# A change to a kernel

A Trainium2 kernel in Tile. Each change is traced through the code before it is run; then its result is given, and at the end why.

## The inputs

From the reference program:

~~~python
D_MODEL = 1024
BATCH = 1
SEQ = 256
DEPTH = 1
DEC_BATCH = 1
DEC_SEQ = 1024
PAST_LEN = 128
MIX_WIDTH = D_MODEL
MLA_WIDTH = MIX_WIDTH // 2
NA_WIDTH = MIX_WIDTH - MLA_WIDTH
MLA_HEADS = 8
MLA_V_DIM = MLA_WIDTH // MLA_HEADS
MLA_NOPE_DIM = 64
MLA_ROPE_DIM = 32
MLA_QK_DIM = MLA_NOPE_DIM + MLA_ROPE_DIM
Q_LORA_RANK = 384
KV_LORA_RANK = 256
ROPE_THETA = 10000.0
Q_BLOCK = 128
NA_HEADS = 8
NA_HEAD_DIM = NA_WIDTH // NA_HEADS
GRID_W = 64
NA_KH = 8
NA_KW = 16
IN_COLS = Q_LORA_RANK + KV_LORA_RANK + MLA_ROPE_DIM + 3 * NA_WIDTH
D_FF = int(math.ceil(8 * D_MODEL / 3 / 256)) * 256
EPS = 1e-6
NEG_INF = -1e30
kernel_name = "hymba_mla_natten_encoder"
_drawn_inputs = setup_inputs
def setup_inputs(seed: int = 0) -> dict:
    key = jax.random.key(seed)
    ks = jax.random.split(key, 20)
    f32 = jnp.float32
    def w(k, shape, fan_in):
        return jax.random.normal(k, shape, f32) * (fan_in ** -0.5)
    def gain(k, shape):
        return 1.0 + 0.05 * jax.random.normal(k, shape, f32)
    L = DEPTH
    return {
        "x_prompt": jax.random.normal(ks[0], (BATCH, SEQ, D_MODEL), f32),
        "x_sample": jax.random.normal(ks[1], (DEC_BATCH, DEC_SEQ, D_MODEL), f32),
        "attn_norm_g": gain(ks[2], (L, D_MODEL)),
        "w_in": w(ks[3], (L, D_MODEL, IN_COLS), D_MODEL),
        "q_norm_g": gain(ks[4], (L, Q_LORA_RANK)),
        "kv_norm_g": gain(ks[5], (L, KV_LORA_RANK)),
        "w_uq": w(ks[6], (L, Q_LORA_RANK, MLA_HEADS * MLA_QK_DIM), Q_LORA_RANK),
        "w_ukv": w(ks[7], (L, KV_LORA_RANK, MLA_HEADS * (MLA_NOPE_DIM + MLA_V_DIM)), KV_LORA_RANK),
        "na_rpb": 0.1 * jax.random.normal(ks[8], (L, NA_HEADS, 2 * NA_KH - 1, 2 * NA_KW - 1), f32),
        "mla_out_g": gain(ks[9], (L, MLA_WIDTH)),
        "na_out_g": gain(ks[10], (L, NA_WIDTH)),
        "w_o": w(ks[11], (L, MIX_WIDTH, D_MODEL), MIX_WIDTH),
        "ffn_norm_g": gain(ks[12], (L, D_MODEL)),
        "w_gate": w(ks[13], (L, D_MODEL, D_FF), D_MODEL),
        "w_up": w(ks[14], (L, D_MODEL, D_FF), D_MODEL),
        "w_down": w(ks[15], (L, D_FF, D_MODEL), D_FF),
        "final_norm_g": gain(ks[16], (D_MODEL,)),
    }
def setup_inputs(seed=0):
    import zlib
    import numpy as np
    out = dict(_drawn_inputs(seed))
    spreads = {}
    factors = {}
    for name, (base, spread) in spreads.items():
        noise = np.random.default_rng([zlib.crc32(name.encode()), seed]).standard_normal(out[name].shape)
        drawn = base * np.exp(spread * noise) if base else spread * noise
        out[name] = __import__('jax').numpy.asarray(drawn.astype(out[name].dtype))
    for name, factor in factors.items():
        out[name] = (out[name] * factor).astype(out[name].dtype)
    return out
~~~

## The kernel

This version passes the check below. Parts that the changes do not touch are left out, as marked.

~~~python
import math
from contextlib import ExitStack
import numpy as np
import concourse.bass as bass
import concourse.tile as tile
from concourse import mybir
from concourse.masks import make_identity
from concourse._compat import with_exitstack
F32 = mybir.dt.float32
F32R = mybir.dt.float32r
AF = mybir.ActivationFunctionType
ALU = mybir.AluOpType
AX = mybir.AxisListType
PSUM = bass.MemoryType.PSUM
P = 128
D = 1024
NTOK_P, NTOK_S = 256, 1024
NTOK = NTOK_P + NTOK_S
NT = NTOK // P
KC = D // P
QR, KVR, RD = 384, 256, 32
CW = QR + KVR + RD
HEADS = 8
PAIRS = HEADS // 2
DH = 64
DFF = 2816
NF = DFF // P
EPS = 1e-6
NEG = -1e30
QSCALE = 96 ** -0.5
NSCALE = 0.125
CHUNKS = ((0, 256), (256, 512), (768, 512))
@with_exitstack
def encoder_trunk(ctx: ExitStack, tc: tile.TileContext, x_tm, x_T, g_attn, w_c, w_v, w_qk,
                  g_q, g_kv, w_qn, w_qr, w_k, w_uv, rpb_s, rpb_p, g_mix, w_o, g_ffn,
                  w_gate, w_up, w_down, g_fin, cos_k, sin_k, m_int, m_edge,
                  m_prompt, y):
    nc = tc.nc
    cT_d = tc.dram_tile([2, 5, P, NTOK], F32R, name="cT_d")
    kr_d = tc.dram_tile([2, RD, NTOK], F32R, name="kr_d")
# ... lines 41 to 46 stand in the diff
    xm_d = [tc.dram_tile([P, D], F32, name=f"xm_d{t}") for t in range(NT)]
    def pool(name, bufs=1, side=None, space=None):
        kw = {"reuse_waits": "tile"}
        if side:
            kw["side"] = side
        if space:
            kw["space"] = space
        return tc.alloc_tile_pool(name=name, bufs=bufs, **kw)
    def load(out, in_):
        nc.sync.dma_start(out=out, in_=in_)
    def store(out, in_):
        nc.scalar.dma_start(out=out, in_=in_)
    def store_p(out, in_):
# ... lines 60 to 65 stand in the diff
    ctx.enter_context(tc.manual_schedule(engines={mybir.EngineType.SP}))
    ident = const.tile([P, P], F32, name="ident")
    make_identity(nc, ident)
    ones = const.tile([P, P], F32, name="ones")
# ... lines 70 to 77 stand in the diff
                                op0=ALU.mult, op1=ALU.add)
        nc.gpsimd.tensor_tensor(out=out, in0=out, in1=mhalf[:, 0:w], op=ALU.pow)
    def split_w(hi, lo, raw):
        nc.gpsimd.tensor_scalar(out=hi, in0=raw, scalar1=1.0, scalar2=1.0, op0=ALU.mult,
                                op1=ALU.mult)
        return nc.gpsimd.tensor_tensor(out=lo, in0=raw, in1=hi, op=ALU.subtract).ins
    def split_ps(hi, lo, ps):
        i = nc.scalar.copy(out=hi, in_=ps)
        nc.vector.tensor_sub(out=lo, in0=ps, in1=hi)
        return i.ins
    def split_ps_scaled(hi, lo, ps, s):
        nc.scalar.activation(hi, ps, AF.Copy, scale=s)
        nc.vector.scalar_tensor_tensor(out=lo, in0=ps, scalar=s, in1=hi,
                                       op0=ALU.mult, op1=ALU.subtract)
    def mm3(out, sh, sl, mh, ml, first, last, onto=False):
        kw = {"skip_group_check": True} if onto else {}
        nc.tensor.matmul(out, lhsT=sh, rhs=mh, start=first, stop=False, **kw)
        nc.tensor.matmul(out, lhsT=sh, rhs=ml, start=False, stop=False, **kw)
        return nc.tensor.matmul(out, lhsT=sl, rhs=mh, start=False, stop=last, **kw).ins
    p1 = pool("p1")
    hT_h = p1.tile([P, KC, NTOK], F32R, name="hT_h")
    hT_l = p1.tile([P, KC, NTOK], F32R, name="hT_l")
    rb = pool("rb", side="right")
    rbw = pool("rbw", side="right")
    ra = pool("ra", side="right")
    rx = pool("rx")
    pa = pool("pa", space=PSUM)
    px = pool("px", space=PSUM, side="right")
    ga = p1.tile([P, KC], F32, name="ga")
    gq_b = ra.tile([P, QR + KVR], F32, name="gq_b")
    ck = ra.tile([P, NT, RD], F32, name="ck")
    sk = ra.tile([P, NT, RD], F32, name="sk")
    wr = ra.tile([P, 2, 3, 256], F32R, name="wr")
    wc, step, rrs = [], {}, {}
    HOLD = {(0, 768): (9, 1), (1, 0): (7, 3), (1, 256): (9, 3), (1, 768): (9, 2)}
    NU = 5
    def split_g(h, l, raw, kc):
        i = nc.scalar.activation(h, raw, AF.Copy, scale=ga[:, kc:kc + 1])
        nc.vector.scalar_tensor_tensor(out=l, in0=raw, scalar=ga[:, kc:kc + 1], in1=h,
                                       op0=ALU.mult, op1=ALU.subtract)
        return i.ins
    def load_wc(kc):
        nm = {0: "wqk_raw", 1: "wqk_h", 2: "wqk_l", 3: "wqk_h", 4: "wqk_l", 7: "wqk_raw"}.get(kc)
        raw = ((rbw if nm == "wqk_raw" else rb).tile([P, KC, P], F32, name=nm,
                                                     bufs=1 if nm == "wqk_raw" else 2)
# ... lines 123 to 126 left out
        cuts = (slice(0, QR), slice(QR, CW)) if kc == 0 else (slice(0, CW),)
        for cs in cuts:
            load(raw[:, cs], w_c[kc][:, cs])
        for cs in cuts:
            split_g(h[:, cs], l[:, cs], raw[:, cs], kc)
        wc.append((h, l))
    def split_x(t, xT, ks=slice(0, KC)):
        sl = (slice(None), ks, slice(t * P, (t + 1) * P))
        nc.scalar.copy(out=hT_h[sl], in_=xT[:, ks])
        nc.vector.tensor_sub(out=hT_l[sl], in0=xT[:, ks], in1=hT_h[sl])
    def load_part(t, a, b):
        load(xu[t][:, a:b], x_T[t, :, a:b])
        split_x(t, xu[t], slice(a, b))
    def load_x(t):
        x = rx.tile([P, D], F32, name="x", bufs=2)
        load(x, x_tm[t * P:(t + 1) * P, :])
        return x
    def rms_x(x):
        ss = ra.tile([P, 1], F32, name="ssx", bufs=2)
        nc.scalar.activation(x, x, AF.Square, accum_out=ss)
# ... lines 147 to 149 left out
    def scale_x(t, xT, r):
        rm = ra.tile([P, P], F32, name="r_m", bufs=2)
# ... lines 152 to 163 left out
    def latents(t, r0=None):
# ... lines 165 to 167 left out
        for kc in range(KC):
            wh, wl = wc[kc]
# ... lines 170 to 172 left out
        ss = ra.tile([P, 2], F32, name="ssc", bufs=2)
        r = ra.tile([P, 2], F32, name="rc", bufs=2)
# ... lines 175 to 194 left out
        step[t, 4] = nc.gpsimd.tensor_tensor(out=r, in0=r, in1=mhalf, op=ALU.pow).ins
# ... lines 196 to 202 left out
        last = t == NT - 1
# ... lines 204 to 210 left out
        step[t, 1] = nc.tensor.transpose(tk[0:RD, 1], c[:, 5 * P:5 * P + RD], ident).ins
# ... lines 212 to 218 left out
        raw = (rbw.tile([P, KC, P], F32, name="wqk_raw").rearrange("p a b -> p (a b)")
               [:, 0:768].rearrange("p (c n) -> p c n", c=3))
        load(raw, w_qr)
        split_w(wr[:, 0], wr[:, 1], raw)
    def rope_q(t, stg):
        ts_ = slice(t * P, (t + 1) * P)
        last = t >= NT - 2
        bank = pa.tile([P, 512], F32, name="lat" if last else "pr", bufs=4 if last else 1)
        pr = bank[:, 0:256]
        for c in range(3):
            step[t, 3] = mm3(pr, stg[:, 0, c], stg[:, 1, c], wr[:, 0, c], wr[:, 1, c],
                             c == 0, c == 2)
        pv = pr.rearrange("p (h d) -> p h d", d=RD)
        t1 = ra.tile([P, HEADS, RD], F32, name="qr1", bufs=2)
        t2 = ra.tile([P, HEADS, RD], F32, name="qr2", bufs=2)
        cb = ck[:, t].unsqueeze(1)
        sb = sk[:, t].unsqueeze(1)
        nc.vector.tensor_mul(out=t1, in0=pv, in1=cb.to_broadcast([P, HEADS, RD]))
        nc.vector.tensor_mul(out=t2[:, :, 0:16], in0=pv[:, :, 16:32],
                             in1=sb[:, :, 0:16].to_broadcast([P, HEADS, 16]))
        nc.vector.tensor_mul(out=t2[:, :, 16:32], in0=pv[:, :, 0:16],
                             in1=sb[:, :, 16:32].to_broadcast([P, HEADS, 16]))
        nc.vector.tensor_add(out=t1, in0=t1, in1=t2)
        tr = bank[:, 256:].rearrange("p (g t) -> p g t", g=2)
        for g in range(2):
            step[t, 2] = nc.tensor.transpose(tr[:, g], t1[:, 4 * g:4 * g + 4].rearrange("p h d -> p (h d)"), ident).ins
        sr = ra.tile([P, 2, 2, P], F32R, name="sr", bufs=2)
        split_ps_scaled(sr[:, 0], sr[:, 1], tr, QSCALE)
        for s in range(2):
            store_r(rope_d[:, s, :, ts_].rearrange("g p t -> p g t"), sr[:, s])
    xu = [rx.tile([P, KC, P], F32, name="xT", bufs=3) for _ in range(3)]
    load(ga, g_attn)
    load_part(0, 0, 2)
    for kc in range(KC):
        load_wc(kc)
        for part in {0: ((1, 0, 2),), 1: ((0, 2, 4), (1, 2, 4)), 3: ((0, 4, 8), (1, 4, 8))}.get(kc, ()):
            load_part(*part)
    load(xu[2], x_T[2])
    split_x(2, xu[2])
    ru = [rms_x(load_x(0))]
    load(gq_b[:, 0:QR], g_q.partition_broadcast(P))
    load(gq_b[:, QR:], g_kv.partition_broadcast(P))
    ru.append(rms_x(load_x(1)))
    for t in (3, 4):
        xu.append(rb.tile([P, KC, P], F32, name="wqk_h", bufs=2))
        load(xu[t], x_T[t])
        split_x(t, xu[t])
        if t == 3:
            load(ck, cos_k)
            load(sk, sin_k)
            ru.append(rms_x(load_x(2)))
            load_wr()
            ru.append(rms_x(load_x(3)))
    ru.append(rms_x(load_x(4)))
    ready, late = {}, []
    for t in range(NT):
        if NU <= t + 3 < NT:
# ... lines 276 to 279 left out
        if t + 5 < NT:
            ready[t + 5] = load_tile(t + 5)
        if t + 3 == NT:
            rx.release()
            px.release()
            rq = pool("rq")
            pj = pool("pj", space=PSUM, side="right")
        if t < NT - 2:
            rope_q(t, stg)
        else:
            late.append(stg)
# ... lines 291 to 310 stand in the diff
        dst = rq if (i // 2) % 2 == 0 else rc
        nm = "qk"[i % 2]
        if i not in qk:
            qk[i] = ([dst.tile([P, NTOK], F32R, name=f"{nm}{x}") for x in "ab"] +
                     [dst.tile([P, NTOK], F32R, name="kl") if nm == "k" else None])
        ab, kl = qk[i][0:2], qk[i][2]
        for c0, cn in chunks:
            o = pj.tile([P, 512], F32, name="pj", bufs=2)[:, 0:cn]
            sl = slice(c0, c0 + cn)
            with ExitStack() as es:
                if (i, c0) in HOLD:
                    es.enter_context(tc.issue_after(step[HOLD[i, c0]]))
                for kc in range(KC):
                    step["qk", i, c0] = mm3(o, wh[:, kc], wl[:, kc], hT_h[:, kc, sl],
                                            hT_l[:, kc, sl], kc == 0, kc == KC - 1)
            with ExitStack() as es:
                if (i, c0) == (1, 768):
                    es.enter_context(tc.issue_after(step["wv", 5]))
                for u in range(2):
                    own, oth = slice(64 * u, 64 * u + 64), slice(64 - 64 * u, 128 - 64 * u)
                    if nm == "q":
                        nc.scalar.activation(ab[u][own, sl], o[own], AF.Copy, scale=NSCALE)
                        nc.vector.scalar_tensor_tensor(out=ab[u][oth, sl], in0=o[own], scalar=NSCALE,
                                                       in1=ab[u][own, sl], op0=ALU.mult,
                                                       op1=ALU.subtract)
                    else:
                        nc.scalar.copy(out=ab[u][own, sl], in_=o[own])
                        nc.scalar.copy(out=ab[u][oth, sl], in_=o[own])
                        nc.vector.tensor_sub(out=kl[own, sl], in0=o[own], in1=ab[u][own, sl])
    for i in range(2):
        with tc.issue_after(step[5 + i, 4]):
            qk_weights(i)
    qk_ftile(0)
    qk_ftile(1, CHUNKS[0:1])
    with tc.issue_after(step["qk", 1, 0]):
        rope_q(NT - 2, late[0])
        rope_q(NT - 1, late[1])
    ra.release()
    rbw.release()
# ... lines 350 to 387 stand in the diff
        for qr in range(16):
            off = rpb_s.offset + p * 31 * 62 + (15 - qr) * 62 + 7
# ... lines 390 to 425 stand in the diff
        last = p == PAIRS - 1
        for d, pairs in enumerate([(2 * n, 2 * n + 1) for n in range(4)] + [None]):
            qts = (0, 1) if pairs is None else tuple(2 + j for j in pairs)
            wide = [[qts[0] - 1], [qts[1] + 1]]
            wide = [[] if pairs is None or not 2 <= w[0] < NT else w for w in wide]
            o = pb.tile([P, 2, 2 * P], F32, name="na_o", bufs=2)
            pts = [rc.tile([P, 2, 3, 2, P], F32R, name="na_pt", bufs=2) for _ in range(2)]
            for u in range(2):
                qt = qts[u]
                kts = list(qts) + wide[u]
                n, k0 = len(kts) * P, min(kts)
                l = rc.tile([P, 2], F32, name="na_l", bufs=3)
                nm = rc.tile([P, 2], F32, name="na_m", bufs=3)
                r = rc.tile([P, 2], F32, name="na_r", bufs=3)
                for hh in range(2):
                    hs = slice(64 * hh, 64 * hh + 64)
                    s = pb.tile([P, 384], F32, name="na_s", bufs=2)[:, 0:n]
# ... lines 443 to 453 stand in the diff
                        bias = bp[:, u, hh]
                    elif qt == 2:
                        bias = bs[hh][:, 1, P:3 * P]
                    elif qt == NT - 1:
                        bias = bs[hh][:, 1, 0:2 * P]
                    else:
                        bias = bs[hh][:, 0]
                    sb = rc.tile([P, 384], F32, name="na_sb", bufs=4)[:, 0:n]
                    nc.vector.tensor_tensor_reduce(out=sb, in0=s, in1=bias, scale=-1.0,
                                                   scalar=3e38, op0=ALU.add, op1=ALU.min,
                                                   accum_out=nm[:, hh:hh + 1])
                    nc.scalar.activation(sb, sb, AF.Exp, scale=-1.0, bias=nm[:, hh:hh + 1],
                                         accum_out=l[:, hh:hh + 1])
                    nc.vector.reciprocal(r[:, hh:hh + 1], l[:, hh:hh + 1])
                    nc.gpsimd.tensor_scalar(out=sb, in0=sb, scalar1=r[:, hh:hh + 1], scalar2=1.0,
                                            op0=ALU.mult, op1=ALU.mult)
                    tp = pb.tile([P, 3, P], F32, name="na_t", bufs=2)[:, 0:len(kts)]
                    for i, kt in enumerate(kts):
                        a = (kt - k0) * P
                        nc.tensor.transpose(tp[:, i], sb[:, a:a + P], ident)
                    pt = pts[hh][:, :, 0:len(kts), u]
                    split_ps(pt[:, 0], pt[:, 1], tp)
                    if u == 0:
                        continue
                    jobs = [(kt, b, slice(0, 2)) for b, kt in enumerate(qts)]
                    jobs += [(w[0], 2, slice(c, c + 1)) for c, w in enumerate(wide) if w]
                    jobs = [(*job, x) for job in jobs for x in range(2)]
# ... lines 481 to 487 stand in the diff
            tmp = rc.tile([P, 2 * P], F32, name="na_h")
            for hh in range(2):
                own, oth = slice(DH * hh, DH * hh + DH), slice(DH - DH * hh, 2 * DH - DH * hh)
# ... lines 491 to 516 stand in the diff
    pj.release()
    lstack, rslot = [], {}
    for nm in ("lc", "lw", "ke", "kp", "qp", "p2", "qA", "lv0"):
        rslot[nm] = pool(nm)
        lstack.append(rslot[nm])
    for nm in ("qC", "rp", "lv1", "ko", "qB"):
        rslot[nm] = pool(nm, side="right")
        lstack.append(rslot[nm])
    lc, lw, p2, rp = (rslot[nm] for nm in ("lc", "lw", "p2", "rp"))
    k_slot = [[rslot["k" + x].tile([P, 2, 1024], F32R, name=f"mk{i}{x}") for i in range(2)]
              for x in "eo"]
    q_slot = [[rslot["q" + x].tile([P, 2, 512], F32R, name=f"mq{i}{x}") for i in range(2)]
# ... lines 529 to 531 left out
    pp2 = [pool("ppa", space=PSUM, side="right")]
# ... lines 533 to 535 left out
    s_count, last_split, last_os = [1], [None], [None]
    def s_tile():
        i = forced.pop(0) if forced else 1 - s_count[0]
        s_count[0] = i
        return (pp2[0], ppb)[i].tile([P, 1024], F32, name=f"S{i}")
    def as_banks(fn, after=()):
        pp2[0].release()
        h = pool("pph", space=PSUM, side="right")
        r = fn(lambda: h.tile([P, 512], F32, name="SH", bufs=2))
        h.release()
        pp2[0] = pool("ppa", space=PSUM, side="right")
        forced[:] = after
        return r
    def small_w(src, n):
        raw = lw.tile([P, 512], F32, name="w2_raw", bufs=2)
        rv_ = raw[:, 0:n * P].rearrange("p (a b) -> p a b", b=P)
        load(rv_, src)
        w = lw.tile([P, 2, 3, P], F32R, name="w2", bufs=3)
        split_w(w[:, 0, 0:n], w[:, 1, 0:n], rv_)
        return w
    cT = [[None] * 5 for _ in range(2)]
    def load_cT(a, b, s):
        x = lc.tile([P, b - a, NTOK], F32R, name=f"cT{s}{a}")
        load_r(x, cT_d[s, a:b].rearrange("c p t -> p c t"))
# ... lines 560 to 562 left out
    def make_V():
        for t in list(range(2, NT)) + [0, 1]:
            ts_ = slice(t * P, (t + 1) * P)
            pv = pp.tile([P, 512], F32, name="o", bufs=2)
            for c in range(2):
                mm3(pv, cT[0][3 + c][:, ts_], cT[1][3 + c][:, ts_], wv2[c][:, 0], wv2[c][:, 1],
                    c == 0, c == 1)
            v = rslot[f"lv{t % 2}"].tile([P, HEADS, 2, DH], F32R, name=f"v{t}")
            split_ps(v[:, :, 0], v[:, :, 1], pv.rearrange("p (h d) -> p h d", d=DH))
# ... lines 572 to 605 left out
        ps = bank()[:, 0:n]
# ... lines 607 to 655 left out
    cur = project_first()
# ... lines 657 to 683 left out
    def attend(p, Q, K, c_lo, c_hi, sample, between=None):
# ... lines 685 to 687 left out
        step = min(512, ntok)
        ngrp = max(1, nkt // 4)
        gk = nkt // ngrp
        for c in range(c_lo, c_hi):
            for i in range(2):
# ... lines 693 to 703 left out
                for u in range(2):
                    us = slice(u * P, (u + 1) * P)
                    qs = slice(q0 + u * P, q0 + (u + 1) * P)
# ... lines 707 to 712 left out
                    nc.scalar.activation(ex, S, AF.Exp, bias=nm[:, u:u + 1], scale=1.0,
                                         accum_out=l[:, u:u + 1])
                    for g in range(ngrp):
                        tp = pp.tile([P, 4, P], F32, name="tp", bufs=2)[:, 0:gk]
                        for j in range(gk):
                            kt = g * gk + j
# ... lines 719 to 734 left out
                for u in range(2):
                    us = slice(u * P, (u + 1) * P)
                    last_os[0] = nc.tensor.transpose(op[:, us], os_[:, us], ident).ins
                ob = p2.tile([P, 2, 2, DH], F32, name="ob", bufs=2)
                nc.scalar.copy(out=ob.rearrange("p u s d -> p (u s d)"), in_=op)
                r = p2.tile([P, 2], F32, name="mr", bufs=3)
                nc.vector.reciprocal(r, l)
                nc.gpsimd.tensor_tensor(out=ob[:, :, 0], in0=ob[:, :, 0], in1=ob[:, :, 1],
                                        op=ALU.add)
                if i == 0:
                    at = p2.tile([P, 2, P], F32, name="at", bufs=2)
                nc.gpsimd.tensor_tensor(out=at[:, :, i * DH:(i + 1) * DH], in0=ob[:, :, 0],
                                        in1=r.unsqueeze(2).to_broadcast([P, 2, DH]),
                                        op=ALU.mult)
            row = base + c * 256
            store(a_d[row:row + 256, p * P:(p + 1) * P].rearrange("(u t) f -> t u f", u=2), at)
    for p in range(PAIRS):
        attend(p, cur[0], cur[1], 0, 1, True, make_V if p == 0 else None)
        if p == 0:
            project_rest(0, cur[0], cur[2])
        attend(p, cur[0], cur[1], 0, 1, False)
        nxt = project_pair(p + 1) if p + 1 < PAIRS else None
        attend(p, cur[0], cur[1], 1, 2, True)
        if nxt:
            project_rest(p + 1, nxt[0], nxt[2])
        attend(p, cur[0], cur[1], 2, 4, True)
        cur = nxt
    for x in reversed(lstack):
        x.release()
    ppb.release()
    pp.release()
    pp2[0].release()
    NQ = NTOK // 2
    NS = NQ // 2
    rS = pool("rS", side="right")
    rY = pool("rY", side="right")
    rA = pool("rA", side="right")
    rB = pool("rB", side="right")
# ... lines 773 to 778 left out
    rw, rt0, rm, rt1, rxm = r3 = [pool(nm) for nm in ("r3w", "r3t0", "r3m", "r3t1", "r3x")]
    po = pool("po", space=PSUM, side="right")
    gm = rw.tile([P, KC], F32, name="gm")
    gf = rm.tile([P, KC], F32, name="gf")
    load(gm, g_mix)
    wo = []
    def load_wo(n, pl, nm):
        raws = pl.tile([P, 2, D], F32, name=nm)
        for j in range(2):
            kc, raw = 2 * n + j, raws[:, j]
            load(raw, w_o[kc])
            nc.gpsimd.tensor_scalar(out=raw, in0=raw, scalar1=gm[:, kc:kc + 1], scalar2=1.0,
                                    op0=ALU.mult, op1=ALU.mult)
            wt = rw.tile([P, 2, D], F32R, name=f"wo{kc}")
            split_w(wt[:, 0], wt[:, 1], raw)
            wo.append(wt)
    mixed = [None]
    def mix_in(t):
        ts_ = slice(t * P, (t + 1) * P)
        mx = rm.tile([P, D], F32, name="m", bufs=3)
# ... lines 799 to 849 stand in the diff
        ss = rm.tile([P, 1], F32, name="ssh", bufs=2)
        r = rm.tile([P, 1], F32, name="rh", bufs=2)
        nc.scalar.activation(h2, x, AF.Square, accum_out=ss)
        store(xm_d[t], x)
        rstd_of(r, ss, D)
        nc.vector.tensor_scalar(out=h2, in0=x, scalar1=r, scalar2=1.0, op0=ALU.mult,
                                op1=ALU.mult)
        c0 = (t % 5) * P
        cs = slice(c0, c0 + P)
        tr = []
        for q in range(2):
            tr.append(po.tile([P, 4, P], F32, name="trm" if t >= NT - 2 and q else "trh", bufs=1))
            for i in range(4):
                kc = 4 * q + i
                nc.tensor.transpose(tr[q][:, i], h2[:, kc * P:(kc + 1) * P], ident)
            o = R[f"{q + 1}{t // 5 + 1}"]
            if q == 0:
                nc.vector.tensor_mul(out=o[:, :, cs], in0=tr[q],
                                     in1=gf[:, 0:4].unsqueeze(2).to_broadcast([P, 4, P]))
            else:
                for i in range(4):
                    nc.scalar.activation(o[:, i, cs], tr[q][:, i], AF.Copy,
# ... lines 872 to 878 left out
        eng = nc.vector if t == NT - 1 else nc.gpsimd
        difference(eng, R["11"][:, :, cs], R["12"][:, :, cs], R["11"][:, :, cs])
        difference(eng, T2[t - 5], R["22"][:, :, cs], R["11"][:, :, cs])
        if t < NT - 2:
# ... lines 883 to 885 left out
    def differences(eng, t):
        cs = slice((t % 5) * P, (t % 5 + 1) * P)
        difference(eng, R["12"][:, :, cs], R["22"][:, :, cs], R["12"][:, :, cs])
        difference(eng, R["21"][:, :, cs], R["21"][:, :, cs], T2[t - 5])
    SRC = {1: R["11"], 2: R["21"], 7: R["12"], 4: R["21"], 5: R["11"], 3: R["22"]}
    T2 = {}
    def split_S(m, cs, src=None):
        src = SRC[m][:, :, cs] if src is None else src
        i0 = nc.scalar.copy(out=S[m][0][:, :, cs], in_=src)
        i1 = nc.vector.tensor_sub(out=S[m][1][:, :, cs], in0=src, in1=S[m][0][:, :, cs])
        return i0.ins, i1.ins
    def split_A(raw):
        hi = rY.tile([P, 4, P], F32R, name="wc", bufs=6)
        lo = rY.tile([P, 4, P], F32R, name="wc", bufs=6)
        i0 = nc.scalar.copy(out=hi, in_=raw)
        i1 = nc.gpsimd.tensor_tensor(out=lo, in0=raw, in1=hi, op=ALU.subtract)
        return hi, lo, i0.ins, i1.ins
    def load_A(i, fp, b, out=None):
        if out is None:
            out = rY.tile([P, 4, P], F32, name=f"A{b}", bufs=2 if b == "11" else 1)
        load(out, src[i][fp, int(b[0]) - 1, int(b[1]) - 1])
# ... lines 907 to 909 left out
    def operand(A, m, s2=None, s4=None):
        if m == 6:
            A["s1"] = rY.tile([P, 4, P], F32, name="sum", bufs=2)
            A["s2"] = rY.tile([P, 4, P], F32, name="sum", bufs=2) if s2 is None else s2
            sum_A(A["s1"], A["21"], A["22"], ALU.add)
            sum_A(A["s2"], A["s1"], A["11"])
            w = split_A(A["s2"])
            if s4:
                A["s4"] = rY.tile([P, 4, P], F32, name=s4)
            else:
                A["s4"] = A["s2"]
            sum_A(A["s4"], A["12"], A["s2"])
            return w
        if m == 7:
            sum_A(A["21"], A["11"], A["21"])
        return split_A(A[{1: "11", 2: "12", 7: "21", 4: "22", 5: "s1", 3: "s4"}[m]])
    src = (w_gate, w_up)
# ... lines 927 to 940 stand in the diff
                with tc.issue_after(mixed[0]):
                    w0[m, i] = operand(A0[i], m)
        if t == 7:
            A0[1]["12"] = load_A(1, 0, "12")
        x = load_x(t)
        last_mm = out_proj(t, *cur, x)
        ffn_in(t, x)
        cur = nxt
    for x in reversed(r3):
        x.release()
    po.release()
    pm.append(pool("pm1", space=PSUM, side="right"))
# ... lines 953 to 956 left out
    DONE = {2: (0, 0), 4: (1, 0), 5: (1, 1), 3: (0, 1)}
    l4 = [pool("l4a"), pool("l4z"), pool("l4b")]
    def product(C, w, m, s, held, bank=None, hold=None):
        bank = 1 - s if bank is None else bank
        if m not in CHAIN:
            held[s] = pm[bank].tile([P, 512], F32, name=f"M{bank}", bufs=4)[:, 0:NS]
        ps = held[s]
        cs = slice(s * NS, (s + 1) * NS)
        for kc in range(4):
            mm3(ps, w[0][:, kc], w[1][:, kc], S[m][0][:, kc, cs], S[m][1][:, kc, cs],
                kc == 0 and m not in CHAIN, kc == 3, m in CHAIN)
        o, a = [x and C[:, x[0], x[1] * NQ + s * NS:x[1] * NQ + (s + 1) * NS] for x in M_OUT[m]]
        if a is None:
            with ExitStack() as es:
                if hold is not None:
                    es.enter_context(tc.issue_after(hold))
                nc.scalar.copy(out=o, in_=ps)
        else:
            nc.vector.tensor_add(out=o, in0=ps, in1=a)
    ACT_OP = {3: ("11",), 4: ("22",), 2: ("21", ALU.add, "22"), 7: ("12", ALU.subtract, "22"),
              1: ("11", ALU.add, "22"), 6: ("21", ALU.subtract, "11"),
              5: ("11", ALU.add, "12")}
    AFTER = {4: (3, 5), 5: (4, 7, 1), 3: (2, 6)}
    INTO = {2: "21", 1: "22", 5: "12"}
    def finish(G, U, which, m, fp):
        if m not in DONE:
            return
        fi, T = DONE[m]
        cs = slice(T * NQ, (T + 1) * NQ)
# ... lines 986 to 989 left out
        def block(X, b):
            T, fi = int(b[0]) - 1, int(b[1]) - 1
            return X[:, fi, T * NQ:(T + 1) * NQ]
        for n in AFTER.get(m, ()):
            src = [block(U, b) for b in ACT_OP[n] if isinstance(b, str)]
            out = src[0]
            if len(src) == 2:
                out = block(G, INTO[n]) if n in INTO else src[0]
                nc.vector.tensor_tensor(out=out, in0=src[0], in1=src[1], op=ACT_OP[n][1])
            (store_p if fp == NF // 2 - 1 else store)(act_d[n][fp], out)
    def build_S(m, after):
        pl, nm = {6: (l4[0], "S6"), 3: (rA, "zA")}.get(m, (l4[2], f"S{m}"))
        S[m] = [pl.tile([P, 4, NQ], F32R, name=nm, bufs=2) for x in "hl"]
        cuts = [(slice(n * P, (n + 1) * P), T2[n]) for n in range(5)] if m == 6 else [
            (slice(s * NS, (s + 1) * NS), None) for s in range(2)]
        for cs, from_ in cuts[:-1] if m == 6 else cuts:
# ... lines 1006 to 1013 left out
        nc.scalar.copy(out=o[:, 0], in_=raw)
# ... lines 1015 to 1037 left out
    for fp in range(NF // 2):
        zp, zn = (rB, "zB") if fp % 2 else (l4[1], "z")
        G, U = C = [zp.tile([P, 2, NTOK], F32, name=zn, bufs=2) for _ in range(2)]
        held = ({}, {})
# ... lines 1042 to 1101 left out
    a_ring.append(r5b.tile([P, 2, NQ], F32R, name="ah"))
    B_OP = {1: ("11", ALU.add, "22"), 3: ("12", ALU.subtract, "22"), 6: ("11", ALU.add, "12"),
            5: ("22",), 2: ("11",), 4: ("21", ALU.subtract, "11"), 7: ("21", ALU.add, "22")}
    def load_w(m, f):
        bs = [b for b in B_OP[m] if isinstance(b, str) and (b, f) not in wraw]
# ... lines 1107 to 1113 left out
        ks = sorted(int(b[0]) - 1 for b in bs if int(b[1]) - 1 == dh)
        at = 2 * f + NF * dh
# ... lines 1116 to 1128 left out
    def w_operand(m, f):
        src = [wraw[b, f] for b in B_OP[m] if isinstance(b, str)]
        raw = src[0]
# ... lines 1132 to 1137 left out
    def put(m, t, ps):
        for b, sign in D_OUT[m]:
            T, hf = int(b[0]) - 1, int(b[1]) - 1
# ... lines 1141 to 1145 left out
    def final(n):
        x = xs[n]
        yo = r5a.tile([P, D], F32, name="yo", bufs=2)
        ss = r5a.tile([P, 1], F32, name="ssy", bufs=3)
        r = r5a.tile([P, 1], F32, name="ry", bufs=3)
        nc.scalar.activation(yo, x, AF.Square, accum_out=ss)
# ... lines 1152 to 1155 left out
    def prepare(n, junk):
        x, half = xs[n], halves[:, n:n + 1]
# ... lines 1158 to 1161 left out
    def final_half(n, ps, cuts):
        x, half = xs[n], halves[:, n:n + 1]
        yo = l5r.tile([P, 2, 512], F32, name=f"w1_{n}").rearrange("p a b -> p (a b)")
        ss = r5a.tile([P, 2], F32, name="ssz", bufs=3)
        r = r5a.tile([P, 1], F32, name="ry", bufs=3)
        for j, cs in enumerate(cuts):
            nc.vector.tensor_add(out=x[:, cs], in0=ps[:, cs], in1=x[:, cs])
            sq = nc.scalar.activation(yo[:, cs], x[:, cs], AF.Square, accum_out=ss[:, j:j + 1]).ins
# ... lines 1170 to 1189 left out
    def bring(m, f):
        if (m, f) in ops:
            return
        load_w(m, f)
        load_a(m, f)
        if m == 5 and f >= NH - EARLY:
            load_w(m, f - NH + EARLY)
        at = 6 if m == 5 else 2
        if at <= f < at + 5 and m in (5, 3, 1):
            n = f - at + (0 if m == 5 else 5)
            if m != 1:
                xs[n] = l5x.tile([P, D], F32, name="x5", bufs=10)
            cs = {5: slice(0, D), 3: slice(512, D), 1: slice(0, 512)}[m]
            load(xs[n][:, cs], xm_d[n][:, cs])
        if m == 5 and f == NH - 1:
            load(gl_b, g_fin.partition_broadcast(P))
    for step in steps[:LOADED]:
        bring(*step)
    for step in steps[:AHEAD]:
        fetch(*step)
    for i, (m, f) in enumerate(steps):
# ... lines 1211 to 1219 left out
        for t in range(5):
# ... lines 1221 to 1233 left out
            elif f == NH - 1:
                sq, args = final_half(t, ps[t], cuts)
# ... lines 1236 to 1252 left out
def _constants():
    po, so = _order()
# ... lines 1255 to 1266 left out
    gg, kr, kj = np.arange(3).reshape(1, 3, 1, 1), r.reshape(1, 1, 16, 1), i.reshape(1, 1, 1, 8)
# ... lines 1268 to 1274 left out
    kc = ((np.arange(256) // P) * 32 + np.arange(256) % 32).reshape(1, 1, 256)
# ... lines 1276 to 1278 left out
def _layout(inp):
    a = {k: np.asarray(v) for k, v in inp.items()}
    po, so = _order()
# ... lines 1282 to 1315 left out
def kernel(**inputs):
# ... lines 1317 to 1321 left out
    for name in _ORDER:
        arrays[f"in_{name}_dram"] = f[name]
        args.append(nc.dram_tensor(f"in_{name}_dram", f[name].shape,
                                   mybir.dt.from_np(f[name].dtype), kind="ExternalInput").ap())
    args.append(nc.dram_tensor("out_0_dram", (NTOK, D), F32, kind="ExternalOutput").ap())
# ... lines 1327 to 1330 left out
    po, so = _order()
# ... lines 1332 to 1336 left out
~~~

## The check

Each version is built for the chip and then run in the instruction-level simulator with its race detector on. The run must end, and the outputs must be finite and agree with the reference within bounds. A version can fail by a data race, a semaphore race, a deadlock, NaN or inf, wrong values, a read of memory that it has not written, or a refusal by the build. The simulator fills memory that was never written with NaN and refuses most reads of bytes that still belong to an earlier tile. Tile gives a tile its slot at its first write; tiles of one tag take their slots in the order in which the code first writes them, while other ready work may be reordered; a deadlock over slots is found when the kernel is built.

## Change 1, to the kernel above

~~~diff
--- before.py
+++ after.py
@@ -41,6 +41,7 @@
     a_d = tc.dram_tile([NTOK, 512], F32, name="a_d")
     bT_d = tc.dram_tile([PAIRS, P, NTOK], F32, name="bT_d")
     vn_d = tc.dram_tile([PAIRS - 1, P, NT, 4 * DH], F32R, name="vn_d")
+    wqk_d = tc.dram_tile([2 * PAIRS, 2, P, KC, P], F32R, name="wqk_d")
     rope_d = tc.dram_tile([2, 2, P, NTOK], F32R, name="rope_d")
     act_d = {m: [tc.dram_tile([P, NTOK // 2], F32, name=f"act{m}_d{f}") for f in range(NF // 2)]
              for m in range(1, 8)}
@@ -60,6 +61,8 @@
         nc.gpsimd.dma_start(out=out, in_=in_)
     def store_r(out, in_):
         nc.scalar.dma_start(out=out.bitcast(F32), in_=in_.bitcast(F32))
+    def store_pr(out, in_):
+        nc.gpsimd.dma_start(out=out.bitcast(F32), in_=in_.bitcast(F32))
     def load_r(out, in_):
         nc.sync.dma_start(out=out.bitcast(F32), in_=in_.bitcast(F32))
     const = pool("const")
@@ -70,8 +73,6 @@
     nc.vector.memset(ones, 1.0)
     mhalf = const.tile([P, 2], F32, name="mhalf")
     nc.vector.memset(mhalf, -0.5)
-    half = const.tile([P, 1], F32, name="half")
-    nc.vector.memset(half, 0.5)
     def rstd_of(out, ss, n):
         w = out.shape[1]
         nc.gpsimd.tensor_scalar(out=out, in0=ss, scalar1=1.0 / n, scalar2=EPS,
@@ -291,20 +292,18 @@
     qk = {}
     wqk = {}
     def qk_weights(i):
+        if i < 2:
+            raw = rbw.tile([P, KC, P], F32, name="wqk_raw")
+            load(raw, w_qk[i])
         wh = rb.tile([P, KC, P], F32R, name="wqk_h", bufs=2)
         wl = rb.tile([P, KC, P], F32R, name="wqk_l", bufs=2)
-        if i < 2:
-            whole = rbw.tile([P, KC, P], F32, name="wqk_raw")
-            load(whole, w_qk[i])
-        for ks in (slice(0, 4), slice(4, 8)):
-            if i < 2:
-                raw = whole[:, ks]
-            else:
-                raw = rcm.tile([P, 4, P], F32, name="wqk_part")
-                load(raw, w_qk[i, :, ks])
-            nc.gpsimd.tensor_tensor(out=raw, in0=raw, op=ALU.mult,
+        if i >= 2:
+            load_r(wh, wqk_d[i, 0])
+            load_r(wl, wqk_d[i, 1])
+        for ks in (slice(0, 4), slice(4, 8)) if i < 2 else ():
+            nc.gpsimd.tensor_tensor(out=raw[:, ks], in0=raw[:, ks], op=ALU.mult,
                                     in1=ga[:, ks].unsqueeze(2).to_broadcast([P, 4, P]))
-            step["qkw"] = split_w(wh[:, ks], wl[:, ks], raw)
+            split_w(wh[:, ks], wl[:, ks], raw[:, ks])
         wqk[i] = wh, wl
     def qk_ftile(i, chunks=CHUNKS):
         wh, wl = wqk[i]
@@ -350,38 +349,65 @@
     pa.release()
     pb = pool("pb", space=PSUM)
     rV = pool("rV", side="right")
+    VORD = ((2, 3), (4, 5), (6, 7), (8, 9), (0, 1))
     def na_values():
-        return rV.tile([P, NT, 2, 2, DH], F32R, name="vn", bufs=2)
+        x = {}
+        for ts in VORD:
+            v = rV.tile([P, 2, 2, 2, DH], F32R, name="vn", bufs=8)
+            for n, t in enumerate(ts):
+                x[t] = v[:, n]
+            x["tiles"] = x.get("tiles", []) + [(ts[0], v)]
+        return x
     first_v = na_values()
     rv = pool("rv", side="right")
-    wv = []
+    wv = [[rv.tile([P, 512], F32R, name=f"wv_{x}{kc}") for x in "hl"] for kc in range(KC)]
+    vs = [rv.tile([P, HEADS - 2, 2, DH], F32R, name="vs", bufs=2) for _ in range(2)]
+    wst = [rv.tile([P, 2, 4, P], F32R, name="wst", bufs=2) for _ in range(2)]
+    raws = [rv.tile([P, 512], F32, name="wv_raw", bufs=8) for _ in range(KC)]
     for kc in range(KC):
-        raw = rv.tile([P, 512], F32, name="wv_raw", bufs=8)
-        load(raw, w_v[kc])
-        h = rv.tile([P, 512], F32R, name=f"wv_h{kc}")
-        l = rv.tile([P, 512], F32R, name=f"wv_l{kc}")
-        step["wv", kc] = split_g(h, l, raw, kc)
-        wv.append((h, l))
+        load(raws[kc], w_v[kc])
+        step["wv", kc] = split_g(*wv[kc], raws[kc], kc)
+    def later_weights(n):
+        i, ks = 2 + n // 2, slice(4 * (n % 2), 4 * (n % 2) + 4)
+        raw = rv.tile([P, 512], F32, name="wv_raw", bufs=8).rearrange("p (a b) -> p a b", b=P)
+        load(raw, w_qk[i, :, ks])
+        nc.gpsimd.tensor_tensor(out=raw, in0=raw, op=ALU.mult,
+                                in1=ga[:, ks].unsqueeze(2).to_broadcast([P, 4, P]))
+        w = wst[n] if n < 2 else rv.tile([P, 2, 4, P], F32R, name="wst", bufs=2)
+        nc.scalar.copy(out=w[:, 0], in_=raw)
+        nc.vector.tensor_sub(out=w[:, 1], in0=raw, in1=w[:, 0])
+        store_pr(wqk_d[i, :, :, ks].rearrange("s p c n -> p s c n"), w)
+    for n in range(4):
+        later_weights(n)
     for t in range(NT):
+        if 1 <= t <= 8:
+            later_weights(3 + t)
         ts_ = slice(t * P, (t + 1) * P)
         pv = pb.tile([P, 512], F32, name="na_t", bufs=2)
         for kc in range(KC):
             mm3(pv, hT_h[:, kc, ts_], hT_l[:, kc, ts_], wv[kc][0], wv[kc][1],
                 kc == 0, kc == KC - 1)
         pv = pv.rearrange("p (h d) -> p h d", d=DH)
-        split_ps(first_v[:, t, :, 0], first_v[:, t, :, 1], pv[:, 0:2])
-        vs = rv.tile([P, HEADS - 2, 2, DH], F32R, name="vs", bufs=3)
-        split_ps(vs[:, :, 0], vs[:, :, 1], pv[:, 2:])
-        store_r(vn_d[:, :, t].rearrange("q p f -> p q f"),
-                vs.rearrange("p (q h) s d -> p q (h s d)", h=2))
+        split_ps(first_v[t][:, :, 0], first_v[t][:, :, 1], pv[:, 0:2])
+        v = vs[t] if t < 2 else rv.tile([P, HEADS - 2, 2, DH], F32R, name="vs", bufs=2)
+        split_ps(v[:, :, 0], v[:, :, 1], pv[:, 2:])
+        store_pr(vn_d[:, :, t].rearrange("q p f -> p q f"),
+                 v.rearrange("p (q h) s d -> p q (h s d)", h=2))
     rv.release()
     qk_ftile(1, CHUNKS[1:])
+    rcm = pool("rcm", side="right")
     rc = pool("rc", side="right")
-    rcm = pool("rcm", side="right")
     qz = [[rcm.tile([P, P], F32R, name=f"qz{hh}{n}") for n in range(2)] for hh in range(2)]
     for hh in range(2):
         for z in qz[hh]:
             nc.gpsimd.memset(z[64 - 64 * hh:128 - 64 * hh].bitcast(F32), 0.0)
+    early = [rcm.tile([P, 4, 2, 64], F32, name="g_p"),
+             rcm.tile([P, 2, 2, 256], F32, name="b_p")]
+    mp_s = rcm.tile([P, 2, 256], F32, name="mp_s")
+    early.append(rcm.tile([P, 2, 2, 384], F32, name="b_s"))
+    mi_s = rcm.tile([P, 2, 384], F32, name="mi_s")
+    load(mi_s[:, 0], m_int)
+    load(mi_s[:, 1], m_edge)
     def na_bias(p):
         g = rcm.tile([P, 16, 2, 24], F32, name="g_s")
         ls = PAIRS * 31 * 62
@@ -390,36 +416,38 @@
             src = bass.AP(rpb_s.tensor, off, [[ls - 1, 8], [31, 32], [1, 24]])
             load(g[8 * qr:8 * qr + 8].rearrange("p r h j -> p (r h) j"), src)
         if p < PAIRS - 1:
-            bs = rc.tile([P, 2, 2, 384], F32, name="b_s")
+            bs = early.pop() if p == 0 else rcm.tile([P, 2, 2, 384], F32, name="b_s")
             bs = [bs[:, hh] for hh in range(2)]
-            bp = rc.tile([P, 2, 2, 256], F32, name="b_p")
+            bp = early.pop() if p == 0 else rcm.tile([P, 2, 2, 256], F32, name="b_p")
         else:
             bs = [rb.tile([P, KC, P], F32, name="wqk_h", bufs=2).rearrange("p a b -> p (a b)")
                   [:, 0:768].rearrange("p (e n) -> p e n", e=2) for _ in range(2)]
             bp = rb.tile([P, 2, 2, 256], F32, name="wqk_l", bufs=2)
-        for e, src in ((1, m_edge), (0, m_int)):
-            for hh in range(2):
-                load(bs[hh][:, e], src)
-        for e in (1, 0):
-            for hh in range(2):
-                gv = g[:, :, hh, :].rearrange("p r (g j) -> p g r j", j=8)
-                for gg in (1, 2, 0):
-                    o = bs[hh][:, e, gg * P:(gg + 1) * P].rearrange("p (r j) -> p r j", j=8)
-                    nc.gpsimd.tensor_tensor(out=o, in0=gv[:, gg], in1=o, op=ALU.add)
+        if p == 0:
+            load(mp_s, m_prompt)
+        for hh in range(2):
+            gv = g[:, :, hh, :].rearrange("p r (g j) -> p g r j", j=8)
+            for e in range(2):
+                for gg in range(3):
+                    nc.gpsimd.tensor_tensor(
+                        out=bs[hh][:, e, gg * P:(gg + 1) * P].rearrange("p (r j) -> p r j", j=8),
+                        in0=gv[:, gg],
+                        in1=mi_s[:, e, gg * P:(gg + 1) * P].rearrange("p (r j) -> p r j", j=8),
+                        op=ALU.add)
         lp = PAIRS * 7 * 254
         for T in range(2):
-            gp = rcm.tile([P, 4, 2, 64], F32, name="g_p")
-            for hh in range(2):
-                load(bp[:, T, hh], m_prompt[:, T])
+            gp = early.pop() if early else rcm.tile([P, 4, 2, 64], F32, name="g_p")
             for qr in range(4):
                 off = rpb_p.offset + p * 7 * 254 + (3 - qr) * 254 + 63 - 32 * T
                 src = bass.AP(rpb_p.tensor, off, [[lp - 1, 32], [127, 8], [1, 64]])
                 load(gp[32 * qr:32 * qr + 32].rearrange("p r h c -> p (r h) c"), src)
             for hh in range(2):
                 for u in range(2):
-                    o = bp[:, T, hh, u * P:(u + 1) * P].rearrange("p (r c) -> p r c", r=4)
-                    step["bias"] = nc.gpsimd.tensor_tensor(
-                        out=o, in0=gp[:, :, hh, 32 * u:32 * u + 32], in1=o, op=ALU.add).ins
+                    us = slice(u * P, (u + 1) * P)
+                    nc.gpsimd.tensor_tensor(
+                        out=bp[:, T, hh, us].rearrange("p (r c) -> p r c", r=4),
+                        in0=gp[:, :, hh, 32 * u:32 * u + 32],
+                        in1=mp_s[:, T, us].rearrange("p (r c) -> p r c", r=4), op=ALU.add)
         return bs, bp
     def na_pair(p, bs, bp, v):
         (qa, qb, _), (ka, kb, kl) = qk[2 * p], qk[2 * p + 1]
@@ -443,11 +471,7 @@
                     qs, ks = slice(qt * P, qt * P + P), slice(k0 * P, k0 * P + n)
                     q, k = (qa, ka) if hh == 0 else (qb, kb)
                     z = qz[hh][u]
-                    with ExitStack() as es:
-                        if p == 0 and d > 0:
-                            es.enter_context(tc.issue_after(step["qkw"]))
-                            es.enter_context(tc.issue_after(step["bias"]))
-                        nc.gpsimd.tensor_copy(out=z[hs], in_=q[hs, qs])
+                    nc.gpsimd.tensor_copy(out=z[hs], in_=q[hs, qs])
                     nc.tensor.matmul(s, lhsT=q[:, qs], rhs=k[:, ks], start=True, stop=False)
                     nc.tensor.matmul(s, lhsT=z, rhs=kl[:, ks], start=False, stop=True)
                     if pairs is None:
@@ -481,7 +505,7 @@
                     for i, (kt, b, cs, x) in enumerate(jobs):
                         step["na", p, d] = nc.tensor.matmul(
                             o[:, hh, cs.start * P:cs.stop * P],
-                            lhsT=v[:, kt, hh].rearrange("p s d -> p (s d)"),
+                            lhsT=v[kt][:, hh].rearrange("p s d -> p (s d)"),
                             rhs=pts[hh][:, x, b, cs].rearrange("p c q -> p (c q)"),
                             start=i == 0, stop=i == len(jobs) - 1, skip_group_check=True).ins
             ob = rc.tile([P, 2 * P], F32, name="na_b", bufs=2)
@@ -491,26 +515,24 @@
                 nc.scalar.copy(out=tmp[own], in_=o[oth, hh])
                 nc.vector.tensor_add(out=ob[own], in0=o[own, hh], in1=tmp[own])
             (store_p if last else store)(bT_d[p, :, qts[0] * P:qts[0] * P + 2 * P], ob)
+    values = [first_v]
     for p in range(PAIRS):
+        if p + 1 < PAIRS:
+            values.append(na_values())
+            for t, v in values[-1]["tiles"]:
+                load_r(v.rearrange("p t h s d -> p t (h s d)"), vn_d[p, :, t:t + 2])
         bias = na_bias(p)
-        if p:
-            v = na_values()
-            load_r(v.rearrange("p t h s d -> p t (h s d)"), vn_d[p - 1])
-        else:
-            v = first_v
-        if p == 0:
-            qk_weights(2)
-            qk_weights(3)
-        na_pair(p, *bias, v)
         if p + 1 < PAIRS:
             for i in range(2):
-                if p:
-                    qk_weights(2 * p + 2 + i)
+                qk_weights(2 * p + 2 + i)
+        na_pair(p, *bias, values[p])
+        if p + 1 < PAIRS:
+            for i in range(2):
                 qk_ftile(2 * p + 2 + i)
     rq.release()
     p1.release()
+    rc.release()
     rcm.release()
-    rc.release()
     rV.release()
     rb.release()
     pb.release()
@@ -799,51 +821,43 @@
         bt = mx[:, 512:].rearrange("p (c q) -> p c q", c=4)
         load(bt, bT_d[:, :, ts_].rearrange("c p t -> p c t"))
         load(mx[:, 0:512], a_d[ts_, :])
-        mn = rm.tile([P, D], F32, name="m", bufs=3)
-        ss = rm.tile([P, 2], F32, name="ssm", bufs=2)
-        r = rm.tile([P, 2], F32, name="rm", bufs=3)
-        ib = rm.tile([P, 1], F32, name="ib", bufs=2)
-        nc.scalar.activation(mn[:, 512:], mx[:, 512:], AF.Square)
-        nc.gpsimd.tensor_tensor(out=mn[:, 512:768], in0=mn[:, 512:768], in1=mn[:, 768:],
-                                op=ALU.add)
-        nc.gpsimd.tensor_tensor(out=mn[:, 512:640], in0=mn[:, 512:640], in1=mn[:, 640:768],
-                                op=ALU.add)
-        sb_ = pm[0].tile([P, 512], F32, name="M0", bufs=4)[:, 0:1]
-        nc.tensor.matmul(sb_, lhsT=mn[:, 512:640], rhs=ones[:, 0:1], start=True, stop=True)
-        nc.scalar.activation(mn[:, 0:512], mx[:, 0:512], AF.Square, accum_out=ss[:, 0:1])
-        nc.vector.tensor_copy(out=ss[:, 1:2], in_=sb_)
-        nc.gpsimd.tensor_scalar(out=ss, in0=ss, scalar1=1.0 / 512, scalar2=EPS, op0=ALU.mult,
-                                op1=ALU.add)
-        nc.gpsimd.tensor_tensor(out=r, in0=ss, in1=mhalf, op=ALU.pow)
-        nc.gpsimd.tensor_tensor(out=ib, in0=ss[:, 1:2], in1=half, op=ALU.pow)
-        mixed[0] = nc.gpsimd.tensor_scalar(out=mn[:, 0:512], in0=mx[:, 0:512], scalar1=r[:, 0:1],
-                                           scalar2=ib, op0=ALU.mult, op1=ALU.mult).ins
-        return mn, bt, r[:, 1:2]
-    def mix_T(t, mn, bt, rb_):
         mT = (rt1 if t % 2 else rt0).tile([P, 2, KC, P], F32R, name=f"mT{t % 2}")
         nc.scalar.copy(out=mT[:, 0, 4:8], in_=bt)
         nc.vector.tensor_sub(out=mT[:, 1, 4:8], in0=bt, in1=mT[:, 0, 4:8])
+        sq = rm.tile([P, D], F32, name="m", bufs=3)
+        ss = rm.tile([P, 2], F32, name="ssm", bufs=2)
+        nc.scalar.activation(sq[:, 512:], mx[:, 512:], AF.Square)
+        for n in (2 * P, P):
+            mixed[0] = nc.gpsimd.tensor_tensor(out=sq[:, 512:512 + n], in0=sq[:, 512:512 + n],
+                                               in1=sq[:, 512 + n:512 + 2 * n], op=ALU.add).ins
         tr = po.tile([P, 4, P], F32, name="trm", bufs=1)
         for kc in range(4):
-            nc.tensor.transpose(tr[:, kc], mn[:, kc * P:(kc + 1) * P], ident)
+            nc.tensor.transpose(tr[:, kc], mx[:, kc * P:(kc + 1) * P], ident)
         last_split[0] = split_ps(mT[:, 0, 0:4], mT[:, 1, 0:4], tr)
-        return mT, rb_
+        nc.scalar.activation(sq[:, 0:512], mx[:, 0:512], AF.Square, accum_out=ss[:, 0:1])
+        ps = pm[0].tile([P, 512], F32, name="M0", bufs=4)[:, 0:1]
+        nc.tensor.matmul(ps, lhsT=sq[:, 512:512 + P], rhs=ones[:, 0:1], start=True, stop=True)
+        nc.vector.tensor_copy(out=ss[:, 1:2], in_=ps)
+        r = rm.tile([P, 2], F32, name="rm", bufs=2)
+        rstd_of(r, ss, 512)
+        return mT, r
     def load_x(t):
         x = rxm.tile([P, D], F32, name="x", bufs=2)
         load(x, x_tm[t * P:(t + 1) * P, :])
         return x
-    def out_proj(t, mT, rb_, x):
+    def out_proj(t, mT, r, x):
         for hf in range(2):
             hs = slice(hf * 512, (hf + 1) * 512)
-            ps = po.tile([P, 512], F32, name="po", bufs=2)
-            with ExitStack() as es:
-                if t == 0 and hf:
-                    es.enter_context(tc.issue_after(last_os[0]))
-                for kc in range(KC):
-                    last = mm3(ps, mT[:, 0, kc], mT[:, 1, kc], wo[kc][:, 0, hs],
-                               wo[kc][:, 1, hs], kc == 0, kc == KC - 1)
-            nc.vector.scalar_tensor_tensor(out=x[:, hs], in0=ps, scalar=rb_, in1=x[:, hs],
-                                           op0=ALU.mult, op1=ALU.add)
+            for n, ps in enumerate((pm[0].tile([P, 512], F32, name="M0", bufs=4),
+                                    po.tile([P, 512], F32, name="po", bufs=2))):
+                with ExitStack() as es:
+                    if t == 0 and hf:
+                        es.enter_context(tc.issue_after(last_os[0]))
+                    for kc in range(4 * n, 4 * n + 4):
+                        last = mm3(ps, mT[:, 0, kc], mT[:, 1, kc], wo[kc][:, 0, hs],
+                                   wo[kc][:, 1, hs], kc == 4 * n, kc == 4 * n + 3)
+                nc.vector.scalar_tensor_tensor(out=x[:, hs], in0=ps, scalar=r[:, n:n + 1],
+                                               in1=x[:, hs], op0=ALU.mult, op1=ALU.add)
         return last
     def ffn_in(t, x):
         h2 = rm.tile([P, D], F32, name="m", bufs=3)
@@ -927,14 +941,14 @@
     pm = [pool("pm0", space=PSUM)]
     for n, (pl, nm) in enumerate(((rw, "wo4"), (rw, "wo5"), (rw, "wo6"), (rt0, "mT0"))):
         load_wo(n, pl, nm)
-    cur = mix_T(0, *mix_in(0))
+    cur = mix_in(0)
     load(gf, g_ffn)
     A0, w0 = ({}, {}), {}
     for t in range(NT):
         with ExitStack() as es:
             if t:
                 es.enter_context(tc.issue_after(last_split[0]))
-            nxt = mix_T(t + 1, *mix_in(t + 1)) if t + 1 < NT else None
+            nxt = mix_in(t + 1) if t + 1 < NT else None
         if t == 6:
             for m, i, b in ((1, 0, "11"), (2, 0, "12"), (1, 1, "11")):
                 A0[i][b] = load_A(i, 0, b)
~~~

### Trace

1. The diff, in order.
 - New DRAM tile `wqk_d`, new helper `store_pr` on the gpsimd queue, and `half` removed.
 - `qk_weights`: for i >= 2 it now loads both halves from `wqk_d`. The `wqk_part` tag and `step["qkw"]` go.
 - `na_values`: five two-token tiles of tag `vn`, bufs=8, instead of one tile with bufs=2.
 - `wv`, `vs`, `wst` and `raws` are named up front. `later_weights` fills `wqk_d`. `vs` drops to 2 buffers.
 - `rcm` is allocated before `rc`. `b_s` and `b_p` move to `rcm`, and masks go to `mi_s` and `mp_s`.
 - `na_bias` adds from the masks. `na_pair` loses two `issue_after` lines and indexes `v[kt][:, hh]`.
 - Main pair loop: values for p + 1 are loaded first, then bias, then weights, then `na_pair`.
 - `mix_in` absorbs `mix_T`. `out_proj` splits each half over an `M0` and a `po` bank.

2. `wqk_d`: does each byte have a writer before its reader? `later_weights(n)` has i = 2 + n//2. n runs 0..3, then 3 + t for t = 1..8 gives 4..11, so n = 0..11 and i = 2..7, two halves each. The last, n = 11, is i = 7, ks 4..8. `qk_weights(2..7)` reads exactly i = 2..7, later in code, and Tile orders a DRAM tile's write before its read. Covered.

3. Is the layout right? The store writes `wqk_d[i, :, :, ks]` as p, s, c, n from `w` [P, 2, 4, P]. The load takes `wqk_d[i, 0]` as [P, KC, P] into `wh`. Part 0 is the high copy and part 1 the remainder `raw - hi`. These agree.

4. Tags in `rv`: eight `wv_raw` tiles are written by the first loads. `later_weights` loads number nine onward follow them in code and need a slot that `split_g(*wv[kc], raws[kc], kc)` or an earlier `later_weights` frees. Those splits need only loads already queued, so they progress. `wst` has bufs=2, and each store needs only its own copy and subtraction. `vs` is alike. No circular wait.

5. Is the `vn` indexing right? `VORD` gives (2,3), (4,5), (6,7), (8,9), (0,1), with `x[t] = v[:, n]`. In `na_pair`, `v[kt][:, hh]` is [P, 2, 64], flattened to 128 columns, as before. `vn_d[p]` feeds `values[p + 1]`, matching the old `vn_d[p - 1]` for pair p. Values and shapes agree.

6. `vn` slots. Each tile is 2*2*2*64*4 = 2048 bytes, and eight slots exist. During the `for t in range(NT)` loop, `first_v` takes five: t = 0 writes tile (0,1), t = 2 writes (2,3), and so on to (8,9). Three slots remain. Every `first_v` tile is read only by `na_pair(0)`: tile (2,3) by d = 0 (kts 2, 3, 4) and d = 1 (wide [3]), tile (0,1) only by d = 4.

7. Now p = 0 of the main loop. Its first lines are `values.append(na_values())` and `load_r(v.rearrange(...), vn_d[p, :, t:t + 2])` for five tiles. Loads for (2,3), (4,5) and (6,7) take the three free slots. The load for (8,9) is a first write that needs a fourth slot, so it must wait until some `first_v` tile is released. Ten tiles want to be live in eight slots. The earliest release is tile (2,3) or a neighbour, after value matmuls of `na_pair(0)`.

8. What does `na_pair(0)` need? The value matmuls read `pts`, produced from `sb`, whose reduce reads `bias` from `bs` or `bp`. Those are written by the adds in `na_bias(0)` from `g`, `gp`, `mi_s` and `mp_s`. The `g_s` bytes come from `load(g[8 * qr:8 * qr + 8]...)`, `mp_s` from `load(mp_s, m_prompt)`, and `gp` likewise. `load` is `nc.sync.dma_start`, the same SP queue as `load_r`. In code they all stand after the five value loads, since `bias = na_bias(p)` follows the append loop.

9. Can SP issue the bias loads while the (8,9) load waits? The kernel enters `tc.manual_schedule(engines={mybir.EngineType.SP})` for its whole body, which takes SP out of reordering: its instructions keep the order of the code. So a load waiting for a slot holds everything behind it on SP. The early mask loads `load(mi_s[:, 0], m_int)` do precede the value loads, but `g_s`, `mp_s` and `g_p` do not.

10. The circle is therefore: value load (8,9) waits for a `first_v` release; that waits for `na_pair(0)` value matmuls; those wait for the `na_bias(0)` adds; those wait for `g_s` loads; those stand behind value load (8,9) on SP. Do the `early` tiles break it? They name `b_s`, `b_p` and `g_p` in advance, but `g_s` is still loaded from SP in `na_bias`. In the old order, `na_bias(p)` stood before the value load, and there `bufs=2` held two whole sets. No line opens the circle. At p = 1 the same shape would recur with `values[1]` holding five slots.

11. The rest, briefly. Pools: right side now stacks rb, rV, rcm, rc and releases rc, rcm, rV, rb, so last-in first-out holds. `out_proj` applies `r[:, n:n + 1]` per half: kc 0..3 are the `a_d` channels with ss[:, 0], kc 4..7 the `bT_d` channels with ss[:, 1], which is correct. Each of the two accumulation groups has its own bank and its own start. `mixed[0]` is set before its use at the operand lines. The gpsimd ops added touch no PSUM. `rv` and `rcm` totals are not formed here.

12. Weighing: values, layout and PSUM use hold up. The slot circle of steps 7 to 10 depends only on printed counts, five plus five against eight, and on SP keeping code order. It would be met while scheduling, before any run. The forecast is a deadlock over the `vn` slots found at build; the remaining doubt is whether the manual schedule keeps SP strictly in code order.

Verdict before the run: it deadlocks (chance of passing: 14 in 100).

### Result

The version deadlocked.

~~~text
DeadlockException: Deadlock detected!
Tile na_s_2331 (needed by I-2333, InstMatmult from kernel.py::475) is waiting for a slot of tag 'na_s' (without tag= or offset=, a tile's tag is its name) of pool 'pb' (bufs=2); all of that tag's slots are held by na_s_2300, na_s_2314.
Tile vn_2232 (needed by I-2237, InstDMACopy from kernel.py::67) is waiting for a slot of tag 'vn' (without tag= or offset=, a tile's tag is its name) of pool 'rV' (bufs=8); all of that tag's slots are held by vn_1695, vn_1696, vn_1697, vn_1698, vn_1699, vn_2229, vn_2230, vn_2231.
If the tiles on a line above must be live at the same time, raise bufs= for their tag or give some of them another tag.
  line 1341, in kernel: with tile.TileContext(nc, schedule_with_timeline_sim=True) as tc:
~~~

## Trying a fix

Steps 7 to 10 found it: vn_2232 is the fourth next-pair tile, the (8, 9) load, with five first_v and three new tiles holding eight slots. na_s_2331 waits behind scores lacking bias, whose loads stand behind it on SP. Loading values after bias and weights opens the circle.

~~~diff
--- before.py
+++ after.py
@@ -518,12 +518,11 @@
     values = [first_v]
     for p in range(PAIRS):
-        if p + 1 < PAIRS:
-            values.append(na_values())
-            for t, v in values[-1]["tiles"]:
-                load_r(v.rearrange("p t h s d -> p t (h s d)"), vn_d[p, :, t:t + 2])
         bias = na_bias(p)
         if p + 1 < PAIRS:
             for i in range(2):
                 qk_weights(2 * p + 2 + i)
+            values.append(na_values())
+            for t, v in values[-1]["tiles"]:
+                load_r(v.rearrange("p t h s d -> p t (h s d)"), vn_d[p, :, t:t + 2])
         na_pair(p, *bias, values[p])
         if p + 1 < PAIRS:
~~~

All SP loads that na_pair(p) needs now precede the value loads that can wait for its releases, and na_pair issues no SP load itself. The same order serves p = 1 and p = 2. The eight slots and all space totals stay unchanged. The remaining risk is a later fault hidden by the build failure, in the weights staged through DRAM or in the output projection's M0 banks. Chance of passing: 80 in 100.

The patched version passed the check.

The run confirms, in the simulator and not on a chip, that loading the values after the bias and the weights removes the deadlock, and that the forecast's hidden faults did not show. The patch cures the fault without another slot. It gives up part of the early prefetch: the three next-pair tiles that fit into free slots are now also issued behind the bias and weight loads. Pairs 1 and 2 use the same loop, so no other place needs mending.

## Why change 1 failed

On a queue that keeps code order, a load that waits for a slot must stand behind every load on that queue that the release of that slot depends on; otherwise the slots must hold the old live tiles plus the new ones up to that load. The order comes from `tc.manual_schedule` for SP. Before the change `na_bias(p)` stood first, each pair after the first loaded its own values in its own iteration, and the `vn` tag's `bufs=2` held two whole sets.

On a chip. The build stops while the instructions are being ordered, so no program exists and nothing reaches a chip.

The trace in hindsight. The forecast was right. Steps 7 to 10 decided it: step 7 counted three free slots and picked the load that waits, which the message bears out, and steps 8 and 9 put the bias loads behind it on SP, which the message does not name but the order of the code gives. Step 6's reads recount correctly: (2,3) by d = 0 and d = 1, (0,1) only by d = 4. The result bears on the doubt of step 12: SP kept code order, for otherwise the waiting value load would not have held back the bias. The `rv` and `rcm` totals that step 11 did not form are not what the failing run reports, but the patched version keeps those allocations and passes.

To carry over. When a change moves a prefetch ahead of the loads its predecessor still needs, on a queue kept in code order, count old plus new live tiles against `bufs`, and check whether what frees a slot depends on a load queued behind the prefetch.
